# Clock-warming filler matmuls and a second output bank for the last experts of layer 1's expert FFN

A Trainium2 kernel in raw Bass, reviewed for correctness before it was run.

## The reference

~~~python
import jax
import jax.numpy as jnp
from jax import lax
import numpy as np
D_MODEL = 1024
BATCH = 1
SEQ = 256
DEPTH = 2
CTX_LEN = 256
GRID_W = 64
EPS = 1e-6
MLA_HEADS = 4
MLA_Q_RANK = 256
MLA_KV_RANK = 128
MLA_NOPE = 64
MLA_ROPE = 32
MLA_V = 64
ROPE_BASE = 10000.0
Q_BLOCK = 128
NA_HEADS = 4
NA_DIM = 64
NA_KR = 8
NA_KC = 16
ML_HEADS = 4
ML_QK = 64
ML_V = 128
ML_CHUNK = 128
N_EXPERTS = 16
D_EXPERT = 1024
EC_FACTOR = 2
MLA_W = MLA_HEADS * MLA_V
NA_W = NA_HEADS * NA_DIM
ML_W = ML_HEADS * ML_V
IN_SIZES = (MLA_Q_RANK, MLA_KV_RANK, MLA_ROPE,
            NA_W, NA_W, NA_W,
            ML_HEADS * ML_QK, ML_HEADS * ML_QK, ML_W, ML_W, 4 * ML_HEADS,
            3 * D_MODEL)
D_IN = sum(IN_SIZES)
kernel_name = 'hybrid_mla_natten_mlstm_ecmoe_diffusion'
def rmsnorm(x, g):
    xf = x.astype(jnp.float32)
    xf = xf * lax.rsqrt(jnp.mean(jnp.square(xf), axis=-1, keepdims=True) + EPS)
    return (xf * g.astype(jnp.float32)).astype(x.dtype)
def split_in(z):
    offs = np.cumsum(IN_SIZES)[:-1].tolist()
    return jnp.split(z, offs, axis=-1)
def rope_2d(n):
    t = jnp.arange(n)
    pos = jnp.stack([t // GRID_W, t % GRID_W], axis=-1).astype(jnp.float32)
    nf = MLA_ROPE // 4
    inv = ROPE_BASE ** (-jnp.arange(nf, dtype=jnp.float32) / nf)
    ang = pos[..., None] * inv
    return jnp.cos(ang), jnp.sin(ang)
def apply_rope_2d(x, cos, sin):
    xs = x.reshape(x.shape[:-1] + (2, 2, MLA_ROPE // 4))
    x1, x2 = xs[..., 0, :], xs[..., 1, :]
    cos, sin = cos.astype(x.dtype), sin.astype(x.dtype)
    out = jnp.stack([x1 * cos - x2 * sin, x1 * sin + x2 * cos], axis=-2)
    return out.reshape(x.shape)
def mla_queries(cq, g_q, w_uq, cos, sin):
    q = jnp.einsum('bnr,rhe->bnhe', rmsnorm(cq, g_q), w_uq)
    q_nope, q_rope = q[..., :MLA_NOPE], q[..., MLA_NOPE:]
    if cos is not None:
        q_rope = apply_rope_2d(q_rope, cos[:, None], sin[:, None])
    return jnp.concatenate([q_nope, q_rope], axis=-1)
def mla_keys_values(ckv, kr, g_kv, w_ukv, cos, sin):
    kv = jnp.einsum('bnr,rhe->bnhe', rmsnorm(ckv, g_kv), w_ukv)
    k_nope, v = kv[..., :MLA_NOPE], kv[..., MLA_NOPE:]
    if cos is not None:
        kr = apply_rope_2d(kr, cos, sin)
    k_rope = jnp.broadcast_to(kr[:, :, None, :], k_nope.shape[:3] + (MLA_ROPE,))
    return jnp.concatenate([k_nope, k_rope], axis=-1), v
def block_attention(q, k, v):
    B, n, H, E = q.shape
    scale = E ** -0.5
    qb = jnp.moveaxis(q.reshape(B, n // Q_BLOCK, Q_BLOCK, H, E), 1, 0)
    def one_block(q_blk):
        s = jnp.einsum('bqhe,bkhe->bhqk', q_blk, k).astype(jnp.float32) * scale
        p = jax.nn.softmax(s, axis=-1).astype(v.dtype)
        return jnp.einsum('bhqk,bkhv->bqhv', p, v)
    o = lax.map(one_block, qb)
    return jnp.moveaxis(o, 0, 1).reshape(B, n, H, v.shape[-1])
def neighbourhood_attention(q, k, v, k_ctx, v_ctx, rpb):
    B, n, H, d = q.shape
    rows = n // GRID_W
    kr = min(NA_KR, rows)
    scale = d ** -0.5
    grid = lambda t: t.reshape(B, rows, GRID_W, H, d)
    qg, kg, vg = grid(q), grid(k), grid(v)
    cols = jnp.arange(GRID_W)
    col_idx = jnp.clip(cols - NA_KC // 2, 0, GRID_W - NA_KC)[:, None] + jnp.arange(NA_KC)[None, :]
    dc = col_idx - cols[:, None]
    n_loc = kr * NA_KC
    def one_row(r):
        rs = jnp.clip(r - kr // 2, 0, rows - kr)
        q_r = lax.dynamic_index_in_dim(qg, r, axis=1, keepdims=False)
        k_win = lax.dynamic_slice_in_dim(kg, rs, kr, axis=1)[:, :, col_idx]
        v_win = lax.dynamic_slice_in_dim(vg, rs, kr, axis=1)[:, :, col_idx]
        dr = rs + jnp.arange(kr) - r
        bias = rpb[:, dr[:, None, None] + NA_KR - 1, dc[None] + NA_KC - 1]
        bias = jnp.transpose(bias, (0, 2, 1, 3)).reshape(H, GRID_W, n_loc).astype(jnp.float32)
        s_loc = jnp.einsum('bwhd,biwjhd->bhwij', q_r, k_win).reshape(B, H, GRID_W, n_loc)
        s_ctx = jnp.einsum('bwhd,bchd->bhwc', q_r, k_ctx)
        s = jnp.concatenate([s_loc.astype(jnp.float32) * scale + bias,
                             s_ctx.astype(jnp.float32) * scale], axis=-1)
        p = jax.nn.softmax(s, axis=-1).astype(v.dtype)
        p_loc = p[..., :n_loc].reshape(B, H, GRID_W, kr, NA_KC)
        return (jnp.einsum('bhwij,biwjhd->bwhd', p_loc, v_win)
                + jnp.einsum('bhwc,bchd->bwhd', p[..., n_loc:], v_ctx))
    o = lax.map(one_row, jnp.arange(rows))
    return jnp.moveaxis(o, 0, 1).reshape(B, n, H, d)
def mlstm_scan(q, k, v, i_pre, f_pre, state, with_out):
    B, H, n, _ = q.shape
    nc = n // ML_CHUNK
    chunks = lambda t: jnp.moveaxis(t.reshape((B, H, nc, ML_CHUNK) + t.shape[3:]), 2, 0)
    tri = jnp.tril(jnp.ones((ML_CHUNK, ML_CHUNK), dtype=bool))
    def step(carry, inp):
        C, nv, m = carry
        qc, kc, vc, ic, fc = inp
        b = jnp.cumsum(jax.nn.log_sigmoid(fc), axis=-1)
        bL = b[..., -1]
        w_log = bL[..., None] - b + ic
        m_new = jnp.maximum(bL + m, jnp.max(w_log, axis=-1))
        decay = jnp.exp(bL + m - m_new)
        w = jnp.exp(w_log - m_new[..., None])
        C_new = decay[..., None, None] * C + jnp.einsum('bhs,bhsv,bhsk->bhvk', w, vc, kc)
        n_new = decay[..., None] * nv + jnp.einsum('bhs,bhsk->bhk', w, kc)
        new = (C_new, n_new, m_new)
        if not with_out:
            return new, None
        d_log = jnp.where(tri, b[..., :, None] - b[..., None, :] + ic[..., None, :], -jnp.inf)
        inter = b + m[..., None]
        m_t = jnp.maximum(inter, jnp.max(d_log, axis=-1))
        a = jnp.exp(inter - m_t)
        s = jnp.einsum('bhtk,bhsk->bhts', qc, kc) * jnp.exp(d_log - m_t[..., None])
        num = a[..., None] * jnp.einsum('bhvk,bhtk->bhtv', C, qc) + jnp.einsum('bhts,bhsv->bhtv', s, vc)
        den = a * jnp.einsum('bhk,bhtk->bht', nv, qc) + jnp.sum(s, axis=-1)
        h = num / jnp.maximum(jnp.abs(den), jnp.exp(-m_t))[..., None]
        return new, h
    state, hs = lax.scan(step, state, (chunks(q), chunks(k), chunks(v), chunks(i_pre), chunks(f_pre)))
    if not with_out:
        return state, None
    return state, jnp.moveaxis(hs, 0, 2).reshape(B, H, n, ML_V)
def mlstm_bidir(mq, mk, mv, mg, mq_c, mk_c, mv_c, mg_c, b_ml, ctx_out):
    def prep(q, k, v, g):
        B, n, _ = q.shape
        th = lambda t, dd: jnp.transpose(t.reshape(B, n, ML_HEADS, dd), (0, 2, 1, 3)).astype(jnp.float32)
        gates = jnp.transpose((g + b_ml).astype(jnp.float32).reshape(B, n, 4, ML_HEADS), (2, 0, 3, 1))
        return th(q, ML_QK), th(k, ML_QK) * (ML_QK ** -0.5), th(v, ML_V), gates
    q, k, v, g = prep(mq, mk, mv, mg)
    qc, kc, vc, gc = prep(mq_c, mk_c, mv_c, mg_c)
    B = q.shape[0]
    zero = (jnp.zeros((B, ML_HEADS, ML_V, ML_QK), jnp.float32),
            jnp.zeros((B, ML_HEADS, ML_QK), jnp.float32),
            jnp.zeros((B, ML_HEADS), jnp.float32))
    fl = lambda t: jnp.flip(t, axis=2)
    s_f, hc_f = mlstm_scan(qc, kc, vc, gc[0], gc[1], zero, ctx_out)
    _, h_f = mlstm_scan(q, k, v, g[0], g[1], s_f, True)
    s_b, hc_b = mlstm_scan(fl(qc), fl(kc), fl(vc), fl(gc[2]), fl(gc[3]), zero, ctx_out)
    _, h_b = mlstm_scan(fl(q), fl(k), fl(v), fl(g[2]), fl(g[3]), s_b, True)
    h = jnp.transpose(h_f + fl(h_b), (0, 2, 1, 3))
    if not ctx_out:
        return h, None
    return h, jnp.transpose(hc_f + fl(hc_b), (0, 2, 1, 3))
def mlstm_output(h, o, g_ml):
    hn = rmsnorm(h, g_ml.reshape(ML_HEADS, ML_V)).reshape(o.shape[:2] + (ML_W,))
    return hn.astype(o.dtype) * jax.nn.sigmoid(o)
def merge(a, b, m, gates, w_br_mla, w_br_na, w_br_ml, w_out):
    g_a, g_b, g_m = jnp.split(jax.nn.sigmoid(gates), 3, axis=-1)
    flat = lambda t: t.reshape(t.shape[:2] + (-1,))
    y = g_a * (flat(a) @ w_br_mla) + g_b * (flat(b) @ w_br_na) + g_m * (m @ w_br_ml)
    return y @ w_out
def token_mixers(h, hc, w_in, g_q, g_kv, w_uq, w_ukv, rpb, b_ml, g_ml,
                 w_br_mla, w_br_na, w_br_ml, w_out, ctx_out):
    n = h.shape[1]
    (cq, ckv, kr, nq, nk, nv, mq, mk, mv, mo, mg, bg) = split_in(h @ w_in)
    (cq_c, ckv_c, kr_c, nq_c, nk_c, nv_c, mq_c, mk_c, mv_c, mo_c, mg_c, bg_c) = split_in(hc @ w_in)
    cos, sin = rope_2d(n)
    k_c, v_c = mla_keys_values(ckv_c, kr_c, g_kv, w_ukv, None, None)
    k_l, v_l = mla_keys_values(ckv, kr, g_kv, w_ukv, cos, sin)
    a = block_attention(mla_queries(cq, g_q, w_uq, cos, sin),
                        jnp.concatenate([k_c, k_l], axis=1), jnp.concatenate([v_c, v_l], axis=1))
    nh = lambda t: t.reshape(t.shape[:2] + (NA_HEADS, NA_DIM))
    b = neighbourhood_attention(nh(nq), nh(nk), nh(nv), nh(nk_c), nh(nv_c), rpb)
    m, m_c = mlstm_bidir(mq, mk, mv, mg, mq_c, mk_c, mv_c, mg_c, b_ml, ctx_out)
    y = merge(a, b, mlstm_output(m, mo, g_ml), bg, w_br_mla, w_br_na, w_br_ml, w_out)
    if not ctx_out:
        return y, None
    a_c = block_attention(mla_queries(cq_c, g_q, w_uq, None, None), k_c, v_c)
    b_c = block_attention(nh(nq_c), nh(nk_c), nh(nv_c))
    y_c = merge(a_c, b_c, mlstm_output(m_c, mo_c, g_ml), bg_c, w_br_mla, w_br_na, w_br_ml, w_out)
    return y, y_c
def expert_choice_ffn(h, w_router, w1, w3, w2):
    B, n, _ = h.shape
    cap = EC_FACTOR * n // N_EXPERTS
    aff = jax.nn.softmax((h @ w_router).astype(jnp.float32), axis=-1)
    g, idx = lax.top_k(jnp.swapaxes(aff, 1, 2), cap)
    bidx = jnp.arange(B)[:, None, None]
    xs = h[bidx, idx]
    hid = jax.nn.silu(jnp.einsum('becd,edf->becf', xs, w1)) * jnp.einsum('becd,edf->becf', xs, w3)
    y = jnp.einsum('becf,efd->becd', hid, w2) * g[..., None].astype(h.dtype)
    return jnp.zeros_like(h).at[bidx, idx].add(y)
def setup_inputs(seed: int = 0) -> dict:
    key = jax.random.key(seed)
    ks = iter(jax.random.split(key, 32))
    nrm = lambda shape, scale: jax.random.normal(next(ks), shape, jnp.float32) * scale
    L, D = DEPTH, D_MODEL
    f_bias = jnp.linspace(3.0, 6.0, ML_HEADS)
    gate_base = jnp.concatenate([jnp.zeros(ML_HEADS), f_bias, jnp.zeros(ML_HEADS), f_bias])
    return {
        'x': nrm((BATCH, SEQ, D), 1.0),
        'c': nrm((BATCH, D), 1.0),
        'ctx': nrm((BATCH, CTX_LEN, D), 1.0),
        'c_ctx': nrm((D,), 1.0),
        'w_mod': nrm((L, D, 6 * D), 0.5 * D ** -0.5),
        'b_mod': nrm((L, 6 * D), 0.02),
        'g_pre1': 1.0 + nrm((L, D), 0.02),
        'g_post1': 1.0 + nrm((L, D), 0.02),
        'g_pre2': 1.0 + nrm((L, D), 0.02),
        'g_post2': 1.0 + nrm((L, D), 0.02),
        'w_in': nrm((L, D, D_IN), D ** -0.5),
        'g_q': 1.0 + nrm((L, MLA_Q_RANK), 0.02),
        'g_kv': 1.0 + nrm((L, MLA_KV_RANK), 0.02),
        'w_uq': nrm((L, MLA_Q_RANK, MLA_HEADS, MLA_NOPE + MLA_ROPE), MLA_Q_RANK ** -0.5),
        'w_ukv': nrm((L, MLA_KV_RANK, MLA_HEADS, MLA_NOPE + MLA_V), MLA_KV_RANK ** -0.5),
        'rpb': nrm((L, NA_HEADS, 2 * NA_KR - 1, 2 * NA_KC - 1), 0.1),
        'b_ml_gates': gate_base + nrm((L, 4 * ML_HEADS), 0.1),
        'g_ml': 1.0 + nrm((L, ML_W), 0.02),
        'w_br_mla': nrm((L, MLA_W, D), MLA_W ** -0.5),
        'w_br_na': nrm((L, NA_W, D), NA_W ** -0.5),
        'w_br_ml': nrm((L, ML_W, D), ML_W ** -0.5),
        'w_out': nrm((L, D, D), D ** -0.5),
        'w_router': nrm((L, D, N_EXPERTS), D ** -0.5),
        'w_e1': nrm((L, N_EXPERTS, D, D_EXPERT), D ** -0.5),
        'w_e3': nrm((L, N_EXPERTS, D, D_EXPERT), D ** -0.5),
        'w_e2': nrm((L, N_EXPERTS, D_EXPERT, D), D_EXPERT ** -0.5),
    }
def reference(x, c, ctx, c_ctx, w_mod, b_mod, g_pre1, g_post1, g_pre2, g_post2, w_in, g_q, g_kv,
              w_uq, w_ukv, rpb, b_ml_gates, g_ml, w_br_mla, w_br_na, w_br_ml, w_out,
              w_router, w_e1, w_e3, w_e2):
    xc = ctx
    for l in range(DEPTH):
        ctx_out = l < DEPTH - 1
        mod = jax.nn.silu(c) @ w_mod[l] + b_mod[l]
        mod_c = jax.nn.silu(c_ctx) @ w_mod[l] + b_mod[l]
        sh1, sc1, gt1, sh2, sc2, gt2 = jnp.split(mod[:, None, :], 6, axis=-1)
        shc1, scc1, gtc1, shc2, scc2, gtc2 = jnp.split(mod_c, 6, axis=-1)
        h = rmsnorm(x, g_pre1[l]) * (1.0 + sc1) + sh1
        hc = rmsnorm(xc, g_pre1[l]) * (1.0 + scc1) + shc1
        y, y_c = token_mixers(h, hc, w_in[l], g_q[l], g_kv[l], w_uq[l], w_ukv[l], rpb[l],
                              b_ml_gates[l], g_ml[l], w_br_mla[l], w_br_na[l], w_br_ml[l],
                              w_out[l], ctx_out)
        x = x + gt1 * rmsnorm(y, g_post1[l])
        h2 = rmsnorm(x, g_pre2[l]) * (1.0 + sc2) + sh2
        x = x + gt2 * rmsnorm(expert_choice_ffn(h2, w_router[l], w_e1[l], w_e3[l], w_e2[l]), g_post2[l])
        if ctx_out:
            xc = xc + gtc1 * rmsnorm(y_c, g_post1[l])
            hc2 = rmsnorm(xc, g_pre2[l]) * (1.0 + scc2) + shc2
            xc = xc + gtc2 * rmsnorm(expert_choice_ffn(hc2, w_router[l], w_e1[l], w_e3[l], w_e2[l]), g_post2[l])
    return x
_drawn_inputs = setup_inputs
def setup_inputs(seed=0):
    import zlib
    import numpy as np
    out = dict(_drawn_inputs(seed))
    spreads = {}
    factors = {'g_post2': 3.091, 'g_q': 7.716, 'g_kv': 2.715, 'rpb': 5.281}
    for name, (base, spread) in spreads.items():
        noise = np.random.default_rng([zlib.crc32(name.encode()), seed]).standard_normal(out[name].shape)
        drawn = base * np.exp(spread * noise) if base else spread * noise
        out[name] = jnp.asarray(drawn.astype(out[name].dtype))
    for name, factor in factors.items():
        out[name] = (out[name] * factor).astype(out[name].dtype)
    return out
~~~

## The kernel before

This version passed the check below.

Parts that the change does not touch are left out, as marked.

~~~python
from contextlib import ExitStack
import numpy as np
import concourse.bass as bass
from concourse import mybir
F32 = mybir.dt.float32
ALU = mybir.AluOpType
ACT = mybir.ActivationFunctionType
AX = mybir.AxisListType
P = 128
D = 1024
KD = D // P
CTX = 256
SEQ = 256
T = CTX + SEQ
EPS = 1e-6
NEG = -1e30
GRID_W = 64
HEADS = 4
Q_RANK = 256
NOPE = 64
ROPE = 32
QK = NOPE + ROPE
NA_KR, NA_KC = 8, 16
RPB_R, RPB_C = 2 * NA_KR - 1, 2 * NA_KC - 1
ML_V = 128
N_EXP = 16
CAP = 32
GROUP = P // CAP
SLOTS = 7
SLOT = 2048
BLK = SLOT // KD
C_CQ, C_CKV, C_NQ, C_NK, C_NV = 0, 256, 416, 672, 928
C_MQ, C_MK, C_MV, C_MO, C_MG, C_BG = 1184, 1440, 1696, 2208, 2720, 2736
MOD_GROUPS = [(l, g) for l in range(2) for g in range(3)]
# ... lines 35 to 75 left out
SUMMED = [{2: 6, 3: 15}, {}]
FIRST_GROUP = (1, 5)
FIRST_SUMMED = [[(0, 1), (), (2,), (3, 4, 5), (6, 7), (), ()], [(), (0, 1, 2), (3, 4), (5,), (6, 7), (), ()]]
def mods_summed(l, u):
    return [(o, u - first) for o, first in SUMMED[l].items() if first <= u < first + KD]
HALVES = (range(4), range(4, 8))
FIRST_DONE = ("first_", "")
# ... lines 83 to 107 left out
PROJECTIONS = ["gate_parts", "mq0", "gate_rows", "mq1", "mk0", "mk1", *(f"mv{h}{t}" for h in range(2) for t in range(4)),
      "nq0", "nq1", "nk0", "nk1", *(f"nv{t}" for t in range(4)), "ckv", "kr_parts", "cq0", "cq1", "kr", "ckv_sum", "cq_sum",
      "mo0", "mo1", *(f"q{h}" for h in range(HEADS)), "k0", "k1", *(f"v{t}" for t in range(4)), "mo2", "mo3"]
FIRST_PROJECTIONS = ["gate_parts", "gate_rows", "mq0", "mq1", "mk0", "mk1"]
ORDERS = [PROJECTIONS, ["mv00"] + [name for name in PROJECTIONS if name != "mv00"]]
PROJECTION_BANK, BANK_USED_BY = [], []
# ... lines 114 to 135 left out
GROUPS = N_EXP // GROUP
EXPERT_LOADS = []
# ... lines 138 to 142 left out
BASE = []
# ... lines 144 to 147 left out
SPARE = [{14: "yg", 17: "xst1", 20: "ya0", 23: "ya1", 56: "mix0", 72: "mix1", 88: "mix2", 104: "mix3", 120: "held", 136: "mixer_consts",
# ... lines 149 to 151 left out
SPARE_ORDER = [[120, 56, 72, 88, 104, 20, 136], [23, 14, 17, 152, 40], [2, 5, 38, 8, 11], [14, 20, 23, 26], [29, 32, 17, 35, 41]]
SLOT_OF, PREVIOUS, USE = [], [], []
# ... lines 154 to 167 left out
EARLY_ORDER = ("P1", "P2", "P6", "P5", "P7", "P3", "P4")
LATE_ORDER = ("P1", "P2", "P5", "P6", "P3", "P4", "P7")
EARLY, BLOCKS = 3, 12
L_TOKENS = (T, SEQ)
# ... lines 172 to 209 left out
def backbone(nc, x, c, ctx, c_ctx, w_mod, b_mod, g_pre1, g_post1, g_pre2, g_post2, w_in, g_q, g_kv, w_uq, w_ukv,
             rpb, b_ml_gates, g_ml, w_br_mla, w_br_na, w_br_ml, w_out, w_router, w_e1, w_e3, w_e2, rope, out):
    with ExitStack() as stack:
        def sb(name, *shape):
            return stack.enter_context(nc.sbuf_tensor(name, [P, *shape], F32))
        sems = {}
        def sem(name):
            if name not in sems:
                sems[name] = stack.enter_context(nc.semaphore(name))
            return sems[name]
        layers = [Layer(0), Layer(1)]
        X = sb("X", 4, D)
# ... lines 222 to 252 left out
        ARENA = 23568
# ... lines 254 to 277 left out
        E = [view(14352 + 2048 * b, 4, T) for b in range(2)]
# ... lines 279 to 299 left out
        BT = view(8192, HEADS, 6, GRID_W)
        Pa = [view(14352 + 512 * b, T) for b in range(2)]
        PT = [view(15376 + 512 * b, T) for b in range(2)]
# ... lines 303 to 324 left out
        GT = view(22400, 2, SEQ)
# ... lines 326 to 348 left out
        ps = stack.enter_context(nc.psum_tensor("ps", [P, 8, 512], F32))
        COL_C, COL_GQ, COL_GKV, COL_GML = 0, 16, 20, 22
# ... lines 351 to 363 left out
        maxima = nc.dram_tensor("maxima", [2, 2 * HEADS, T], F32)
        gates1 = nc.dram_tensor("gates1", [2, 2, D], F32)
# ... lines 366 to 495 left out
        def _(pool):
# ... lines 497 to 725 left out
            for l, L in enumerate(layers):
# ... lines 727 to 729 left out
                for g in range(GROUPS):
# ... lines 731 to 733 left out
                    for si in range(L.ns):
                        for c2 in range(2):
                            g_ = aff[:, c2 * L.ns + si, GROUP * g:GROUP * (g + 1)].rearrange("p (e j) -> p e j", j=1)
                            own(pool.tensor_tensor(Sgs[l][:, si, c2, :].rearrange("p (e j) -> p e j", e=GROUP),
                                                   hots[l][:, si, c2, :].rearrange("p (e j) -> p e j", e=GROUP),
                                                   g_.to_broadcast([P, GROUP, CAP]), ALU.mult))
                    pool.nop().then_inc(sem("weighted"), 1)
                    if g == 0:
                        pool.wait_ge(used, expert_load(l, 3, 0, 3) + 1 if l else expert_load(l, 2, 0, 3) + 1)
                        pool.memset(Ya[:, 4 - L.nt:4, :], 0.0).then_inc(sem("ya_added"), 1)
                if l == 0:
                    consts_again()
                    params_again()
                    gates_weights(1)
                    rope_weights(1)
                    v_ones(1)
                    rel_bias(1)
        @block.tensor
        def _(pe):
            taken = [0]
            def next_slot():
                n = taken[0]
                taken[0] += 1
                pe.wait_ge(landed(n), 16 * USE[n])
                return w_slot(n)
            def transpose(o, i, n):
                return pe.transpose(o, i, ident[0:n, 0:n])
            def keep_busy(n, cols):
                for _ in range(n):
                    pe.matmul(ps[:, 1, 0:cols], ident[:, :], X[:, 3, 0:cols], start=True, stop=True)
            def keep_clock(n, b):
                for _ in range(n):
                    pe.matmul(ps[:, b, 0:P], ident[:, :], ident[:, :], start=True, stop=True)
            def first_mod(q, k):
                w = next_slot()[:, 0:D].rearrange("p (j n) -> p j n", j=4)
                for j in range(4):
                    mm = pe.matmul(ps[32 * j:32 * j + 32, 5 + q, 0:256], cT[:, k, :], w[:, j, :], start=k == 0, stop=k == KD - 1,
                                   skip_group_check=True)
                mm.then_inc(used, 1)
            def mods_done(l, u):
                mods = mods_summed(l, u - 2) + mods_summed(l, u - 1)
                if mods:
                    o, k = mods[-1]
                    pe.wait_ge(sem("mod_part"), KD * (o - 1) + k + 1)
                taken[0] += len(mods)
                return len(mods)
            def mod_sum(o, acc):
                pe.wait_ge(sem("mod_part"), KD * o)
                pe.wait_ge(sem("mod_row"), o)
                streams = mod_streams(o)
                for s in streams:
                    for j in range(4):
                        mm = pe.matmul(ps[32 * j:32 * j + 32, 6, :], pick[:, s, :], acc[s][:, 512 * j:512 * j + 512],
                                       start=s == streams[0], stop=s == 1, skip_group_check=True)
                mm.then_inc(sem("mod_summed"), 1)
            def merge_mods(l, u):
# ... lines 790 to 851 left out
            for l, L in enumerate(layers):
# ... lines 853 to 866 left out
                else:
                    def h1_turn(t):
                        for k in range(KD):
                            mm = pe.matmul(ps[:, post_bank(t) + k // 4, k % 4 * P:(k % 4 + 1) * P], X[:, t, k * P:(k + 1) * P],
                                           diag[:, t, :], start=True, stop=True)
                            if k % 4 == 3:
                                mm.then_inc(sem("h1_tr"), 1)
# ... lines 874 to 897 left out
                def first_rows(k, names):
                    for name in names:
# ... lines 900 to 902 left out
                        mm = pe.matmul(ps[:, PROJECTION_BANK[pj_index(0, name)], :], w[:, :].rearrange("p (k n) -> p k n", k=KD)[:, k, j * P:(j + 1) * P],
                                       hT[:, k, :], start=k == 0, stop=k == KD - 1, skip_group_check=True)
                        if k == KD - 1:
                            assert pj[0] == pj_index(0, name)
# ... lines 907 to 1046 left out
                pe.wait_ge(sem("proj_taken"), BANK_USED_BY[i] + 1)
                pe.matmul(ps[64:96, PROJECTION_BANK[i], :], sum4[:, :], kr_parts, start=True, stop=True).then_inc(used, 1)
                slot_done[0] = False
                pe.matmul(ps[96:128, PROJECTION_BANK[i], 0:SEQ], sum4_turned[:, :], kr_parts[:, CTX:T], start=True, stop=True)\
# ... lines 1051 to 1084 left out
                def score(i):
# ... lines 1086 to 1092 left out
                    else:
                        a, b = nq[p0:p0 + 64, h // 2, t * P:(t + 1) * P], nk[p0:p0 + 64, h // 2, 0:nkey]
                    pe.matmul(ps[:, i % 2, 0:nkey], a, b, start=True, stop=True).then_inc(sem("attn_score"), 1)
                def turn(i):
                    kind, h, t = L.units[i]
# ... lines 1098 to 1116 left out
                def gate_matmul(n, p, k, w):
# ... lines 1118 to 1121 left out
                    A, B, C = (ps[:, b, 0:L_TOKENS[l] // 2] for b in product_banks(n))
# ... lines 1123 to 1229 left out
                def spread_gate2():
                    row = gate_row(l, 2)
                    for si, s in enumerate(L.streams):
                        for half in range(2):
                            g = si * 2 + half
                            r = 32 * (2 + half) + s
                            pe.matmul(ps[:, 4 + g, :], ident[:, r:r + 1].to_broadcast([P, P]), row,
                                      start=True, stop=True).then_inc(sem("g2_ready"), 1)
                pe.wait_ge(sem("merged"), before("merged", l) + KD)
                wo = [blk(next_slot()) for nb in range(D // BLK)]
                o = 0
                for t in L.chunks:
                    for nb in range(D // BLK):
                        if t == L.chunks[-1] and nb == 2:
                            pe.wait_ge(sem("router_scaled"), l + 1)
                            pe.wait_ge(sem("mod_col"), 6 if l else 4)
                            for si, s in enumerate(L.streams):
                                mm = pe.matmul(ps[:, 6, si * P:(si + 1) * P], ones[:, :], wsh[:, s, :, :].rearrange("p k e -> p (k e)"),
                                               start=True, stop=True)
                            mm.then_inc(sem("shift_ready"), 1)
                        if o >= 6:
# ... lines 1251 to 1282 left out
                def logit_parts(js):
                    pe.wait_ge(sem("xt_act"), before("xt_act", l) + js[-1] + 1)
                    pe.wait_ge(sem("xt_dve"), before("xt_dve", l) + js[-1] + 1)
                    for j in js:
                        t = L.chunks[j]
                        for r in range(2):
                            for b in range(4):
                                mm = pe.matmul(ps[32 * b:32 * b + 32, parts_bank(L, j), t * P:(t + 1) * P], wrs[:, t // 2, 4 * r + b, :],
                                               XTs[l][:, t, 4 * r + b, :], start=r == 0, stop=r == 1, skip_group_check=True)
                    mm.then_inc(sem("logit_parts"), 1)
                def logit_sums(js):
                    pe.wait_ge(sem("lgT_ready"), before("lgT_ready", l) + (2 if js[-1] == L.nt - 1 else 1))
                    for j in js:
                        t = L.chunks[j]
                        at = (t % 2 * L.ns + L.streams.index(t // 2)) * N_EXP
                        mm = pe.matmul(ps[:, parts_bank(L, j) + 1, at:at + N_EXP], lgT[:, t * P:(t + 1) * P], sum4[:, 0:N_EXP],
                                       start=True, stop=True)
                    mm.then_inc(sem("logits"), 1)
                for j in range(L.nt):
# ... lines 1302 to 1313 left out
                else:
                    pe.wait_ge(sem("mod_part"), 4 * KD)
                    pe.wait_ge(sem("mod_row"), 4)
                    for j in range(4):
                        mm = pe.matmul(ps[32 * j:32 * j + 32, 6, :], pick[:, 1, :], mod4_acc[j], start=True, stop=True)
                    mm.then_inc(sem("mod_summed"), 1)
                R = N_EXP * L.ns
# ... lines 1321 to 1324 left out
                mm.then_inc(sem("choice_tr"), 1)
                keep_busy(6, 512)
                pe.wait_ge(sem("choice_ready"), before("choice_ready", l) + 2)
                for c2 in range(2):
                    mm = transpose(ps[:, 3, 32 * c2:32 * c2 + R], csum[0:R, c2 * P:(c2 + 1) * P], R)
                mm.then_inc(sem("choice_tr"), 1)
                keep_busy(3, 256)
                M, NT, NW = L.M, L.NT, L.NW
                nb, NB_ = NW // P, 4 * L.ns
                def gather(g, pieces):
                    pe.wait_ge(sem("rows_scaled"), before("rows_scaled", l) + 2 * L.ns * (g + 1))
# ... lines 1336 to 1360 left out
                def scatter(g):
# ... lines 1362 to 1364 left out
                    for o in range(NB_):
                        si, c2, half = o // 4, (o // 2) % 2, o % 2
                        if o >= 4:
                            pe.wait_ge(sem("ya_added"), before("ya_added", l) + NB_ * g + (o - 4 + 2))
                        pe.matmul(ps[:, 4 + o % 4, :], GT[:, si, c2 * P:(c2 + 1) * P], Yg[:, si, half * 512:(half + 1) * 512],
                                  start=True, stop=True).then_inc(sem("scattered"), 1)
                def sums_into_banks(os):
                    for o in os:
                        si, c2, half = o // 4, (o // 2) % 2, o % 2
                        mm = pe.matmul(ps[:, final_bank(L, o), :], ident[:, :],
                                       Ya[:, 2 * L.streams[si] + c2, half * 512:(half + 1) * 512],
                                       start=True, stop=False, skip_group_check=True)
                def last_scatter():
                    for o in range(NB_):
# ... lines 1379 to 1381 left out
                            pe.wait_ge(sem("y_half"), 2 * l + half + 1)
                        if o == 7:
                            sums_into_banks((7,))
                        pe.matmul(ps[:, final_bank(L, o), :], GT[:, si, c2 * P:(c2 + 1) * P], Yg[:, si, half * 512:(half + 1) * 512],
                                  start=False, stop=True, skip_group_check=True).then_inc(sem("scattered"), 1)
                def expert_in(e, m):
                    for q in range(4):
                        if e % GROUP == 0 and m == 0:
                            x_at = 2 * (e // GROUP) + q // 2 + 1
                            pe.wait_ge(sem("xs_lat"), before("xs_lat", l) + x_at)
                            if L.ns == 2:
                                pe.wait_ge(sem("xs_ctx"), before("xs_ctx", l) + x_at)
                        w = next_slot().rearrange("p (k n) -> p k n", k=2)
                        if q == 0 and e:
                            if m == 0:
                                pe.wait_ge(sem("silu"), before("silu", l) + e)
                            else:
                                pe.wait_ge(sem("hid_ready"), before("hid_ready", l) + e)
                        for k in range(2):
                            kk = 2 * q + k
                            for j in range(NT):
                                mm = pe.matmul(ps[M * j:M * j + M, m, 0:NW], XSTs[l][e // GROUP % 2][:, kk, e % GROUP, 0:M],
                                               w[:, k, j * NW:(j + 1) * NW], start=kk == 0, stop=kk == KD - 1)
                        mm.then_inc(used, 1)
                def turn_units(e):
                    pe.wait_ge(sem("hid_ready"), before("hid_ready", l) + e + 1)
                    for b in range(nb):
                        mm = transpose(ps[:, 2, b * P:(b + 1) * P], hids[l][:, paired(b)], P)
                    mm.then_inc(sem("hid_tr"), 1)
                def expert_out(e):
                    if e == N_EXP - 1 and L.ns == 2:
                        sums_into_banks((4, 5))
                    pe.wait_ge(sem("hidT_ready"), before("hidT_ready", l) + e + 1)
                    if e == N_EXP - 1 and L.ns == 2:
                        sums_into_banks((6,))
                    if e:
                        pe.wait_ge(sem("y_taken"), before("y_taken", l) + e)
                    for q in range(4):
                        w = next_slot().rearrange("p (k n) -> p k n", k=2)
                        last = e == N_EXP - 1 and q == 3
                        for k, j in [(k, j) for j in range(NT) for k in range(2)] if last else [(k, j) for k in range(2) for j in range(NT)]:
                            kk = 2 * q + k
                            mm = pe.matmul(ps[M * j:M * j + M, 3, 0:NW],
                                           hidTs[l][:, (kk % nb) * P + (kk // nb) * M:(kk % nb) * P + (kk // nb) * M + M],
                                           w[:, k, j * NW:(j + 1) * NW], start=kk == 0, stop=kk == KD - 1)
                            if last and k == 1 and j < NT - 1:
                                mm.then_inc(sem("y_parts"), 1)
                        mm.then_inc(used, 1)
                        if e == N_EXP - 1 and l == 1 and q < 3:
                            keep_busy(1, 512)
                gather(0, gather_pieces(L, 0))
                for e in range(N_EXP + 1):
                    if e < N_EXP:
                        expert_in(e, 0)
                    if e:
                        turn_units(e - 1)
                    g, at = divmod(e, GROUP)
                    if e == N_EXP - 2:
                        pe.wait_ge(sem("ya_added"), before("ya_added", l) + 1 + NB_ * (GROUPS - 1))
                        spread_gate2()
                    if at == 1 and g:
                        if l == 0 and g == 1:
                            pe.wait_ge(sem("mod_col"), 5)
                        scatter(g - 1)
                    pieces = gather_pieces(L, g + 1)
                    if at == 2 and g + 1 < GROUPS:
                        gather(g + 1, pieces[1:2])
                    if at == 3 and g + 1 < GROUPS:
                        turn_gates(g)
                        if l == 0 and g == 0:
                            mod_turn(4)
                    if e == N_EXP - 1:
                        pe.wait_ge(sem("gt_ready"), before("gt_ready", l) + GROUPS)
                        sums_into_banks((0,))
# ... lines 1456 to 1470 left out
        def _(act):
            done = [0]
            def own(ins):
                done[0] += 1
                ins.then_inc(sem("act_own"), 1)
                act.wait_ge(sem("act_own"), done[0])
            def copy(o, i):
                return act.activation(o, i, ACT.Copy)
            def rstd(o, i, n):
# ... lines 1480 to 1483 left out
            def mod_cols(o):
                l, g = MOD_GROUPS[o]
                act.wait_ge(sem("mod_tr"), o + 1)
                src = ps[:, 7, :].rearrange("p (b j r) -> p b j r", b=4, r=32)[:, :, :, 0:2]
                copy(modT[:, l, g, :, :, :], src).then_inc(sem("mod_col"), 1)
            def norm_stat(which, t, junk):
                own(act.activation(junk, X[:, t, :], ACT.Square, accum_out=stat[:, t:t + 1]))
# ... lines 1491 to 1513 left out
            act.wait_ge(sem("consts_ready"), 1)
            own(copy(vcol[:, 0:30], ps[:, 7, 0:30]))
            for s, at in ((1, 0), (0, 8)):
                ins = copy(cT[:, :, s:s + 1], vcol[:, at:at + 8].rearrange("p (k a) -> p k a", a=1))
            ins.then_inc(sem("vcol_ready"), 1)
            exp_ln()
            for l, L in enumerate(layers):
                tq, nt = L.tq, L.nt
                if l == 0:
# ... lines 1523 to 1525 left out
                    for t in range(2, 4):
                        for b in range(2):
                            act.wait_ge(sem("n1_tr"), 2 * t + b + 1)
                            copy(hT[:, 4 * b:4 * b + 4, t * P:(t + 1) * P],
                                 ps[:, 2 * (t % 2) + b, :].rearrange("p (k n) -> p k n", k=4)).then_inc(sem("raw_lat"), 1)
                    act.wait_ge(sem("raw_ctx"), 4)
                    for q in range(2):
                        act.wait_ge(sem(FIRST_DONE[q] + "mod_tr"), 1)
                        for b in range(2):
                            src = ps[:, 7, P * b:P * b + P].rearrange("p (v h r) -> p v h r", v=2, h=2)[:, :, :, 0:2]
                            ins = copy(modT[:, 0, 0, b:4:2, q:4:2, :].rearrange("p h v r -> p v h r"), src)
                        ins.then_inc(sem(FIRST_DONE[q] + "mod_col"), 1)
                        act.wait_ge(sem(FIRST_DONE[q] + "mod_col"), 1)
# ... lines 1539 to 1568 left out
                def rows_turned_taken():
                    act.wait_ge(sem("rows_tr"), before("rows_tr", l) + 1)
                    copy(gcol, ps[:, 4, 0:256].rearrange("p (t r) -> p t r", t=4))
                    act.activation(enm, ps[:, 4, 256:512].rearrange("p (t r) -> p t r", t=4), ACT.Exp, scale=-1.0)\
                        .then_inc(sem("cols_ready"), 1)
# ... lines 1574 to 1628 left out
                for hp in range(HEADS // 2):
                    b = bank(l, f"k{hp}")
                    copy(kT[0:64, 2 * hp, :], b[0:64, :])
                    took_plain(kT[0:64, 2 * hp + 1, :], b[64:128, :])
                for t in range(4):
# ... lines 1634 to 1638 left out
                def pt_copy(i):
                    n_ = T if L.units[i][2] >= 2 else CTX
                    act.wait_ge(sem("attn_tr"), before("attn_tr", l) + i + 1)
                    if i >= 2:
                        act.wait_ge(sem("attn_v"), before("attn_v", l) + i // 2)
                    copy(PT[i % 2][:, 0:n_], ps[:, 2 + i % 2, 0:n_]).then_inc(sem("attn_pt"), 1)
                half1, half2 = (slice(L.t0 + L_TOKENS[l] // 2 * i, L.t0 + L_TOKENS[l] // 2 * (i + 1)) for i in range(2))
                def part_copy(n, name, g0, g1):
                    if name in ("P2", "P7", "P3"):
                        return
                    A, B, C = (ps[:, b, 0:L_TOKENS[l] // 2] for b in product_banks(n))
                    dst, src = dict(P1=(g0[:, half1], A), P6=(g1[:, half1], A), P5=(g1[:, half2], C),
                                    P4=(g0[:, half2], A if n < EARLY else B))[name]
                    act.wait_ge(sem("products"), product_done(l, n, name))
                    copy(dst, src).then_inc(sem("part_copied"), 1)
                nu = len(L.units)
                for i in range(nu + 1):
# ... lines 1656 to 1692 left out
                def gate2_taken(G):
                    for si, s in enumerate(L.streams):
                        for half in range(2):
                            act.wait_ge(sem("g2_ready"), before("g2_ready", l) + 2 * si + half + 1)
                            copy(G[:, s, 512 * half:512 * half + 512], ps[:, 4 + 2 * si + half, :]).then_inc(sem("g2_taken"), 1)
                def post_stat(which, t, y, junk):
                    own(act.activation(junk, y, ACT.Square, accum_out=stat[:, 40 + t:41 + t]))
# ... lines 1700 to 1715 left out
                def rows_turned(j):
                    act.wait_ge(sem("xt_lo"), before("xt_lo", l) + j + 1)
                    copy(XTs[l][:, L.chunks[j], 0:4, :], ps[:, turned_bank(L, j), :].rearrange("p (k t) -> p k t", k=4))\
                        .then_inc(sem("xt_act"), 1)
                def parts_taken(js, n):
                    cols = slice(L.chunks[js[0]] * P, (L.chunks[js[-1]] + 1) * P)
                    act.wait_ge(sem("logit_parts"), before("logit_parts", l) + n)
                    copy(lgT[:, cols], ps[:, parts_bank(L, js[-1]), cols]).then_inc(sem("lgT_ready"), 1)
                for j in range(nt - 1):
                    rows_turned(j)
# ... lines 1726 to 1738 left out
                NW = L.NW
# ... lines 1740 to 1749 left out
                def gathered_ctx(g):
                    for k in range(KD):
                        b, i = divmod(k, 4)
                        if i == 0:
                            act.wait_ge(sem("gathered"), gathered_by(L, g, b, 0))
                        ins = act.activation(XSTs[l][g % 2][:, k, :, 0:CAP],
                                             ps[:, 4 + b, i * P:(i + 1) * P].rearrange("p (e j) -> p e j", e=GROUP),
                                             ACT.Identity, bias=mod_col(l, SH2, k, 0), scale=mod_col(l, SC2, k, 0))
                        if i == 3:
                            ins.then_inc(sem("xs_ctx"), 1)
                def gates_turned(g):
                    act.wait_ge(sem("gt_tr"), before("gt_tr", l) + g + 1)
                    copy(GT[:, 0:L.ns, :], ps[:, 4, 0:256 * L.ns].rearrange("p (s t) -> p s t", s=L.ns)).then_inc(sem("gt_ready"), 1)
                scale_rows(0)
                if L.ns == 2:
                    gathered_ctx(0)
                for e in range(N_EXP + 1):
                    if e < N_EXP:
                        act.wait_ge(used, expert_load(l, e, 0, 3) + 1)
                        if e:
                            act.wait_ge(sem("hid_ready"), before("hid_ready", l) + e)
                        act.activation(sghs[l][:, 0:NW], ps[:, 0, 0:NW], ACT.Silu).then_inc(sem("silu"), 1)
                    if e:
                        act.wait_ge(sem("hid_tr"), before("hid_tr", l) + e)
                        copy(hidTs[l][:, 0:NW], ps[:, 2, 0:NW]).then_inc(sem("hidT_ready"), 1)
                    if e == N_EXP:
                        exp_ln()
                        for j in (1, 3):
                            if j * CAP // L.M < L.NT - 1:
                                act.wait_ge(sem("y_parts"), before("y_parts", l) + j * CAP // L.M + 1)
                            else:
                                act.wait_ge(used, expert_load(l, N_EXP - 1, 2, 3) + 1)
                            si, at = y_piece(L, j)
                            copy(Yg[3 * CAP:4 * CAP, si, at:at + NW], ps[j * CAP:(j + 1) * CAP, 3, 0:NW])\
                                .then_inc(sem("y_half"), 1)
                    g, at = divmod(e, GROUP)
                    if e == N_EXP - 2:
                        gate2_taken(G2s[l])
                        gates_turned(GROUPS - 1)
                    if at == 1 and g + 1 < GROUPS:
                        scale_rows(g + 1)
                    if at == 2 and g + 1 < GROUPS and L.ns == 2:
                        gathered_ctx(g + 1)
                    if at == 3 and g + 1 < GROUPS:
                        gates_turned(g)
                        if l == 0 and g == 0:
                            mod_cols(4)
                def post_last(j):
                    act.wait_ge(sem("scattered"), before("scattered", l) + 4 * L.ns * (GROUPS - 1) + 2 * (j + 1))
                    b = final_bank(L, 2 * j)
                    at = stat[:, 40 + L.chunks[j]:41 + L.chunks[j]]
                    act.activation(junk2, ps[:, b:b + 2, :].rearrange("p b n -> p (b n)"), ACT.Square, accum_out=at)\
                        .then_inc(sem("post2_squared"), 1)
                    act.wait_ge(sem("post2_squared"), 2 + j)
                    rstd(at, at, D).then_inc(sem("post2_rstd"), 1)
                def post_halves(j):
                    t = L.chunks[j]
                    at, part = stat[:, 40 + t:41 + t], stat[:, 48 + j:49 + j]
# ... lines 1808 to 1833 left out
        def _(dve):
# ... lines 1835 to 1887 left out
            def diagonal(t):
                dve.wait_ge(sem("n1_rstd"), before("n1_rstd", 1) + t + 1)
                dve.tensor_scalar(diag[:, t, :], ident[:, :], stat[:, t:t + 1], None, ALU.mult).then_inc(sem("diag_ready"), 1)
            def h1_bank(t, b):
                dve.wait_ge(sem("h1_tr"), 2 * t + b + 1)
# ... lines 1893 to 1899 left out
            for l, L in enumerate(layers):
# ... lines 1901 to 2087 left out
                def gate_add(n, quarter, g0, g1):
                    A, B, C = (ps[:, b, 0:L_TOKENS[l] // 2] for b in product_banks(n))
# ... lines 2090 to 2182 left out
                R = N_EXP * ns
# ... lines 2184 to 2205 left out
                def per_token(at):
                    return stat[:, at:at + 2 * ns].rearrange("p (a e) -> p a e", e=1).to_broadcast([P, 2 * ns, N_EXP])
                own(dve.tensor_reduce(stat[:, 52:52 + 2 * ns], lgs, AX.X, ALU.max, negate=True))
                dve.tensor_tensor(lgs, lgs, per_token(52), ALU.add).then_inc(sem("lg_shift"), 1)
                dve.wait_ge(sem("lg_exp"), before("lg_exp", l) + 1)
# ... lines 2211 to 2216 left out
                own(dve.tensor_copy(wk[0][0:R, :], ps[0:R, 2, 0:SEQ]))
                for r in range(CAP // 8):
                    own(dve.max(top8[0:R, :], wk[r % 2][0:R, :]))
                    own(dve.match_replace(wk[(r + 1) % 2][0:R, :], top8[0:R, :], wk[r % 2][0:R, :], -1.0))
# ... lines 2221 to 2226 left out
                own(dve.tensor_copy(pmT[:, :, 0:R], ps[:, 3, 0:64].rearrange("p (c r) -> p c r", c=2)[:, :, 0:R]))
                io = iota[:, :].rearrange("p (a j) -> p a j", a=1).to_broadcast([P, GROUP, CAP])
                def one_hot(g):
                    if g:
                        dve.wait_ge(sem("weighted"), before("weighted", l) + g)
                        dve.wait_ge(sem("rows_scaled"), before("rows_scaled", l) + 2 * ns * g)
                    for si in range(ns):
                        for c2 in range(2):
                            at = si * N_EXP + GROUP * g
                            pm = pmT[:, c2, at:at + GROUP].rearrange("p (e j) -> p e j", j=1).to_broadcast([P, GROUP, CAP])
                            dve.tensor_tensor(hots[l][:, si, c2, :].rearrange("p (e j) -> p e j", e=GROUP), io, pm, ALU.is_equal)\
                                .then_inc(sem("hot_ready"), 1)
# ... lines 2239 to 2241 left out
                NW, NB_ = L.NW, 4 * ns
                def gathered_lat(g):
                    for k in range(KD):
                        b, i = divmod(k, 4)
                        if i == 0:
                            dve.wait_ge(sem("gathered"), gathered_by(L, g, b, ns - 1))
                        ins = dve.tensor_scalar(XSTs[l][g % 2][:, k, :, (ns - 1) * CAP:ns * CAP],
                                                ps[:, 6 + b, i * P:(i + 1) * P].rearrange("p (e j) -> p e j", e=GROUP),
                                                mod_col(l, SC2, k, 1), mod_col(l, SH2, k, 1), ALU.mult, ALU.add)
# ... lines 2251 to 2255 left out
                        y = Ya[:, 2 * L.streams[si] + c2, half * 512:(half + 1) * 512]
                        dve.wait_ge(sem("scattered"), before("scattered", l) + g * NB_ + (o + 1))
                        dve.tensor_tensor(y, y, ps[:, 4 + o % 4, :], ALU.add).then_inc(sem("ya_added"), 1)
                gathered_lat(0)
                for e in range(N_EXP + 1):
                    g, at = divmod(e, GROUP)
                    if at == 0 and g + 1 < GROUPS:
                        one_hot(g + 1)
                    if at == 1 and g:
                        scatter_add(g - 1)
                    if at == 2 and g + 1 < GROUPS:
                        gathered_lat(g + 1)
                    if e < N_EXP:
                        dve.wait_ge(sem("silu"), before("silu", l) + e + 1)
                        dve.wait_ge(used, expert_load(l, e, 1, 3) + 1)
                        dve.tensor_tensor(hids[l][:, 0:NW], sghs[l][:, 0:NW], ps[:, 1, 0:NW], ALU.mult)\
                            .then_inc(sem("hid_ready"), 1)
                    if e == N_EXP:
                        for j in (0, 2):
                            if j * CAP // L.M < L.NT - 1:
                                dve.wait_ge(sem("y_parts"), before("y_parts", l) + j * CAP // L.M + 1)
                            else:
                                dve.wait_ge(used, expert_load(l, N_EXP - 1, 2, 3) + 1)
                            si, at = y_piece(L, j)
                            dve.tensor_copy(Yg[3 * CAP:4 * CAP, si, at:at + NW], ps[j * CAP:(j + 1) * CAP, 3, 0:NW])\
                                .then_inc(sem("y_taken"), 1)
                    elif e:
                        ee = (e - 1) % GROUP
                        dve.wait_ge(used, expert_load(l, e - 1, 2, 3) + 1)
                        for j in range(4):
                            si, at = y_piece(L, j)
                            ins = dve.tensor_copy(Yg[ee * CAP:(ee + 1) * CAP, si, at:at + NW],
                                                  ps[j * CAP:(j + 1) * CAP, 3, 0:NW])
                        ins.then_inc(sem("y_taken"), 1)
                def scaled(j):
                    t = L.chunks[j]
                    if j % 2 == 0:
                        dve.wait_ge(sem("g2_taken"), before("g2_taken", l) + j + 2)
                    dve.wait_ge(sem("post2_squared"), 2 + j)
                    b = final_bank(L, 2 * j)
                    own(dve.tensor_tensor(Ya[:, t, :], ps[:, b:b + 2, :].rearrange("p b n -> p (b n)"), G2s[l][:, t // 2, :], ALU.mult))
                def scaled_halves(j):
                    t = L.chunks[j]
                    if j == 0:
                        dve.wait_ge(sem("g2_taken"), before("g2_taken", l) + 2)
                    for half in range(2):
                        dve.wait_ge(sem("post2_squared"), before("post2_squared", l) + 2 * j + half + 1)
                        cols = slice(half * 512, half * 512 + 512)
                        own(dve.tensor_tensor(Ya[:, t, cols], ps[:, final_bank(L, 2 * j + half), :], G2s[l][:, t // 2, cols], ALU.mult))
# ... lines 2305 to 2362 left out
def y_piece(L, j):
    return (j % 2, (j // 2) * L.NW) if L.ns == 2 else (0, j * L.NW)
_INS = ['x', 'c', 'ctx', 'c_ctx', 'w_mod', 'b_mod', 'g_pre1', 'g_post1', 'g_pre2', 'g_post2', 'w_in', 'g_q', 'g_kv',
        'w_uq', 'w_ukv', 'rpb', 'b_ml_gates', 'g_ml', 'w_br_mla', 'w_br_na', 'w_br_ml', 'w_out',
        'w_router', 'w_e1', 'w_e3', 'w_e2']
def kernel(**inputs):
# ... lines 2369 to 2374 left out
    for name in _INS:
        a = _np.ascontiguousarray(inputs[name])
        arrays[f"in_{name}_dram"] = a
        args.append(nc.dram_tensor(f"in_{name}_dram", a.shape, _mybir.dt.from_np(a.dtype), kind="ExternalInput").ap())
    a = rope_table()
    arrays["rope_dram"] = a
    args.append(nc.dram_tensor("rope_dram", a.shape, _mybir.dt.from_np(a.dtype), kind="ExternalInput").ap())
    args.append(nc.dram_tensor("out_0_dram", (1, SEQ, D), _mybir.dt.from_np(_np.dtype("float32")), kind="ExternalOutput").ap())
# ... lines 2383 to 2386 left out
~~~

## The change

The change keeps TensorE busy while it waits for expert weights at the end of layer 1, so that its clock does not fall back. A helper `keep_warm` issues dummy matmuls into columns 256:512 of the bank in use, which layer 1's experts leave free because their outputs are 256 columns wide. The fillers follow the first three weight pieces of each product of experts 14 and 15. Expert 15's output also moves from bank 3 to bank 1, so it need not wait until expert 14's output has been copied out, and the two readers of that output follow it.

~~~diff
--- before.py
+++ after.py
@@ -760,8 +760,11 @@
                 return pe.transpose(o, i, ident[0:n, 0:n])
             def keep_busy(n, cols):
                 for _ in range(n):
                     pe.matmul(ps[:, 1, 0:cols], ident[:, :], X[:, 3, 0:cols], start=True, stop=True)
+            def keep_warm(n, b):
+                for _ in range(n):
+                    pe.matmul(ps[:, b, 256:512], ident[:, :], X[:, 3, 0:256], start=True, stop=True, skip_group_check=True)
             def keep_clock(n, b):
                 for _ in range(n):
                     pe.matmul(ps[:, b, 0:P], ident[:, :], ident[:, :], start=True, stop=True)
             def first_mod(q, k):
@@ -1402,8 +1405,10 @@
                             for j in range(NT):
                                 mm = pe.matmul(ps[M * j:M * j + M, m, 0:NW], XSTs[l][e // GROUP % 2][:, kk, e % GROUP, 0:M],
                                                w[:, k, j * NW:(j + 1) * NW], start=kk == 0, stop=kk == KD - 1)
                         mm.then_inc(used, 1)
+                        if l and e >= N_EXP - 2 and q < 3:
+                            keep_warm(2, m)
                 def turn_units(e):
                     pe.wait_ge(sem("hid_ready"), before("hid_ready", l) + e + 1)
                     for b in range(nb):
                         mm = transpose(ps[:, 2, b * P:(b + 1) * P], hids[l][:, paired(b)], P)
@@ -1413,23 +1418,24 @@
                         sums_into_banks((4, 5))
                     pe.wait_ge(sem("hidT_ready"), before("hidT_ready", l) + e + 1)
                     if e == N_EXP - 1 and L.ns == 2:
                         sums_into_banks((6,))
-                    if e:
+                    y_bank = 1 if l and e == N_EXP - 1 else 3
+                    if e and y_bank == 3:
                         pe.wait_ge(sem("y_taken"), before("y_taken", l) + e)
                     for q in range(4):
                         w = next_slot().rearrange("p (k n) -> p k n", k=2)
                         last = e == N_EXP - 1 and q == 3
                         for k, j in [(k, j) for j in range(NT) for k in range(2)] if last else [(k, j) for k in range(2) for j in range(NT)]:
                             kk = 2 * q + k
-                            mm = pe.matmul(ps[M * j:M * j + M, 3, 0:NW],
+                            mm = pe.matmul(ps[M * j:M * j + M, y_bank, 0:NW],
                                            hidTs[l][:, (kk % nb) * P + (kk // nb) * M:(kk % nb) * P + (kk // nb) * M + M],
                                            w[:, k, j * NW:(j + 1) * NW], start=kk == 0, stop=kk == KD - 1)
                             if last and k == 1 and j < NT - 1:
                                 mm.then_inc(sem("y_parts"), 1)
                         mm.then_inc(used, 1)
-                        if e == N_EXP - 1 and l == 1 and q < 3:
-                            keep_busy(1, 512)
+                        if l and e >= N_EXP - 2 and q < 3:
+                            keep_warm(2 if e == N_EXP - 2 else 1, y_bank)
                 gather(0, gather_pieces(L, 0))
                 for e in range(N_EXP + 1):
                     if e < N_EXP:
                         expert_in(e, 0)
@@ -1779,9 +1785,9 @@
                                 act.wait_ge(sem("y_parts"), before("y_parts", l) + j * CAP // L.M + 1)
                             else:
                                 act.wait_ge(used, expert_load(l, N_EXP - 1, 2, 3) + 1)
                             si, at = y_piece(L, j)
-                            copy(Yg[3 * CAP:4 * CAP, si, at:at + NW], ps[j * CAP:(j + 1) * CAP, 3, 0:NW])\
+                            copy(Yg[3 * CAP:4 * CAP, si, at:at + NW], ps[j * CAP:(j + 1) * CAP, 1 if l else 3, 0:NW])\
                                 .then_inc(sem("y_half"), 1)
                     g, at = divmod(e, GROUP)
                     if e == N_EXP - 2:
                         gate2_taken(G2s[l])
@@ -2276,9 +2282,9 @@
                                 dve.wait_ge(sem("y_parts"), before("y_parts", l) + j * CAP // L.M + 1)
                             else:
                                 dve.wait_ge(used, expert_load(l, N_EXP - 1, 2, 3) + 1)
                             si, at = y_piece(L, j)
-                            dve.tensor_copy(Yg[3 * CAP:4 * CAP, si, at:at + NW], ps[j * CAP:(j + 1) * CAP, 3, 0:NW])\
+                            dve.tensor_copy(Yg[3 * CAP:4 * CAP, si, at:at + NW], ps[j * CAP:(j + 1) * CAP, 1 if l else 3, 0:NW])\
                                 .then_inc(sem("y_taken"), 1)
                     elif e:
                         ee = (e - 1) % GROUP
                         dve.wait_ge(used, expert_load(l, e - 1, 2, 3) + 1)
~~~

## The check

The check is the build for the chip, then a run in the instruction-level simulator with its race detector on. The run must end, and the outputs must be finite and agree with the reference within bounds. The ways it can end:

A. it passes
B. a data race: two accesses to the same memory (SBUF, PSUM or DRAM) that nothing orders, a PSUM bank conflict among them
C. a semaphore race: a wait that different increments can meet, or an increment or clear that is not ordered with a wait and can change what the wait sees
D. deadlock or hang: instructions wait on each other for ever, whether the build finds the cycle, the simulator stops, or the run times out
E. NaN or inf turns up in an output or on the way
F. wrong values: finite, but they differ from the reference by more than the check allows
G. a read of memory that was never written or still holds another tile's data, or an access out of bounds
H. the build refuses the kernel: no space, an operand or instruction that the hardware rules do not allow, or a check of the builder such as low-precision accumulation
I. the chip stops the program with an error

## The review, before the run

**Geometry.** In layer 1, `y_piece` gives `(0, j * L.NW)` for j in 0..3 over D = 1024, so NW = 256, NT = 4 and M = 32. One expert product is therefore four accumulation groups, one per 32-partition quadrant, in columns 0:256 of one bank. Each runs over kk = 0..7 with `start=kk == 0, stop=kk == KD - 1`. Each weight piece q supplies two values of kk, so the groups stay open across all four pieces.

**Least trusted place: `keep_warm` inside an open group.** It runs after q = 0, 1 and 2, into the bank being accumulated: `m` in `expert_in`, `y_bank` in `expert_out`. Its matmul is `pe.matmul(ps[:, b, 256:512], ident[:, :], ..., start=True, stop=True, skip_group_check=True)`. The columns are disjoint from 0:256, so no data bytes are overwritten.

The written-bits are a different matter. The Trainium skill's PSUM page says that a matmul with the start flag clears the bits of the whole 2 KiB bank in every quadrant it writes, whichever columns it names. `ident[:, :]` has 128 columns, so all four quadrants are cleared.

Trace expert 14, m = 0:
- q = 0: kk = 0 starts the groups and kk = 1 adds. Two fillers then clear the bits of columns 0:256.
- q = 1: kk = 2 has `start=False` and finds clear bits, so it overwrites the sum of kk 0..1. kk = 3 adds, and the fillers clear again.
- q = 2: kk = 4 overwrites, kk = 5 adds, and the fillers clear.
- q = 3: kk = 6 overwrites, kk = 7 adds, and the result is read.

Only kk = 6 and 7 survive, a quarter of the contraction. This hits both input products and the output product of experts 14 and 15. `skip_group_check=True` switches off a check on the filler; it does not preserve bits. The replaced `keep_busy(1, 512)` wrote bank 1 while the group was open in bank 3, so it cleared nothing live.

**Size of the error.** Two of 16 experts are wrong, each on 32 of 256 latent tokens, so up to 64 rows are affected. The branch goes through an rmsnorm with `g_post2` scaled by 3.091 and no later layer follows. The values remain finite, but the error is far above rounding.

**Bank 1 reuse.** `expert_in(15, 1)` fills bank 1 and DVE reads it before `hid_ready`. `turn_units(15)` waits for that, and `expert_out` then waits for `hidT_ready`. The overwrite is ordered.

**Dropped `y_taken` wait.** It protected bank 3, which expert 15 no longer writes in layer 1. DVE still copies expert 14 from bank 3 before its expert 15 pieces, in its own order. The number of increments is unchanged.

**Readers.** ACT (j = 1, 3) and DVE (j = 0, 2) both use `1 if l else 3`, matching `y_bank`. Layer 0 keeps bank 3.

**Fillers against readers.** They follow only q < 3. The reader of a complete product waits for `used` from q = 3, or for `y_parts`, both later in PE order. Earlier contents of the bank are released by the `silu`, `hid_ready` or `y_taken` wait before q = 0. No bank conflict was found.

**Counts and operands.** `keep_warm` increments nothing and takes no weight slot, so `used` is intact. It reads part of `X[:, 3, ...]`, which the old filler already read in this phase; the final residual write to X comes after the scatter. Columns 256:512 are not read by these consumers in layer 1, and the shapes are legal.

**Remaining doubt.** A group check on the unskipped `start=False` matmuls might object before the numbers are compared. A simulator clearing bits only on the written columns would let the version pass.

A 8%, B 2%, C 1%, D 2%, E 1%, F 80%, G 1%, H 4%, I 1%.

Forecast: F

## The result

The version gave wrong values.

~~~text
output 0 (1, 256, 1024): relative error 2.041e-01 (under 2e-2 is asked for); farthest at (0, 88, 441): -4.962409019470215 for 3.6493208408355713
~~~

## The repair

A later version passed the same check. Against the failing version:

~~~diff
--- before.py
+++ after.py
@@ -757,19 +757,19 @@
                 pe.wait_ge(landed(n), 16 * USE[n])
                 return w_slot(n)
             def transpose(o, i, n):
                 return pe.transpose(o, i, ident[0:n, 0:n])
             def keep_busy(n, cols):
                 for _ in range(n):
                     pe.matmul(ps[:, 1, 0:cols], ident[:, :], X[:, 3, 0:cols], start=True, stop=True)
             def keep_warm(n, b):
                 for _ in range(n):
-                    pe.matmul(ps[:, b, 256:512], ident[:, :], X[:, 3, 0:256], start=True, stop=True, skip_group_check=True)
+                    pe.matmul(ps[:, b, 256:512], ident[:, :], X[:, 3, 0:256], start=False, stop=True, skip_group_check=True)
             def keep_clock(n, b):
                 for _ in range(n):
                     pe.matmul(ps[:, b, 0:P], ident[:, :], ident[:, :], start=True, stop=True)
             def first_mod(q, k):
                 w = next_slot()[:, 0:D].rearrange("p (j n) -> p j n", j=4)
                 for j in range(4):
                     mm = pe.matmul(ps[32 * j:32 * j + 32, 5 + q, 0:256], cT[:, k, :], w[:, j, :], start=k == 0, stop=k == KD - 1,
                                    skip_group_check=True)
                 mm.then_inc(used, 1)
~~~

## Why

**The fault.** The filler `pe.matmul(ps[:, b, 256:512], ident[:, :], X[:, 3, 0:256], start=True, stop=True, skip_group_check=True)` runs with its start flag set while other accumulation groups are open in the same bank. The calls are `keep_warm(2, m)` after a weight piece of `expert_in` and `keep_warm(2 if e == N_EXP - 2 else 1, y_bank)` after one of `expert_out`. Both run for q = 0, 1 and 2 of experts 14 and 15 in layer 1.

In layer 1 a product consists of four groups, one per 32-partition quadrant, in columns 0:256. Each group adds kk = 0..7 with `start=kk == 0`, and each q supplies two values of kk. After q = 0 all four groups are therefore open.

The Trainium skill's "PSUM — Partial Sum Buffer" page states that a start matmul clears the written-bits of the whole bank in every quadrant its output touches, while leaving the data it does not write. The filler's output covers 128 partitions, so it clears the bits under columns 0:256 in all four quadrants. The next matmul with `start=False` then overwrites its target.

The order is as follows:
- kk = 0 and 1 are summed, then the filler clears the bits.
- kk = 2 overwrites and kk = 3 adds, then the filler clears.
- kk = 4 overwrites and kk = 5 adds, then the filler clears.
- kk = 6 overwrites and kk = 7 adds, and the result is read.

One quarter of each contraction survives. Both input products of experts 14 and 15 and their output products are cut this way. Each expert serves 32 tokens, so at most 64 of the 256 output rows are wrong. Every value stays finite, and the tool reports a relative error of 2.041e-01. The farthest element has the wrong sign: -4.96 for 3.65.

**The repair.** One token changes: the filler's `start=True` becomes `start=False`. The filler no longer clears bits, so kk = 2 to 7 add to the earlier sums. The kk = 0 matmuls have already cleared the bits of columns 256:512. The first filler there overwrites, and later ones accumulate values that this product's readers do not read, since they take columns 0:256. This is a cure, because the lost partial sums are kept.

**What the repair did not need to change.** The passing version leaves these unchanged:
- the move of expert 15's output to bank 1;
- the dropped `y_taken` wait;
- the readers' `1 if l else 3`;
- `skip_group_check=True`, the trip conditions and the filler counts.

The old `keep_busy(1, 512)` in `expert_out` also used `start=True`, but it wrote bank 1 while the open groups lay in bank 3.

**Not settled.** The message does not say which rows are wrong, apart from one element in row 88, nor how the relative error is formed. The partial sums themselves were not printed. Separate handling for each product was not run. Whether the fillers keep the clock up as intended is not shown by any run above.

## On a chip

It would do harm on a chip: the partial sums of experts 14 and 15 would be overwritten and the output would be wrong, with no error raised. This rests on the Trainium skill's "PSUM — Partial Sum Buffer" page, which gives the bank-by-quadrant clearing as measured on trn2; no run on a chip is shown.

## The review in hindsight

The review was right in letter and cause. The deciding step was to treat disjoint columns as safe for the data only: "no data bytes are overwritten. The written-bits are a different matter." It then traced the three filler calls between the four weight pieces and found that only kk = 6 and 7 remain.

Comparing with the removed `keep_busy(1, 512)` also helped. That filler had the same start flag but a different bank from the open groups, which separated the harmless old pattern from the harmful new one.

The checks on the moved bank, the dropped wait and the readers hold up, since the passing version keeps all of them. The doubts it left, that a group check might object first and that a simulator might clear only the written columns, are closed by the result together with the one-token repair.

## What to carry to other kernels

When a filler, dummy or helper matmul is put into a bank that holds an open accumulation, check its start flag against the whole bank and every 32-partition quadrant it writes; separate columns protect the data but not the written-bits. Trace the open group past each insertion point and ask whether its next `start=False` matmul still finds its bits set. When fillers move from an idle bank into the bank in use, a flag that was harmless before has to be judged again.
